# A change to a kernel

A Trainium2 kernel in raw Bass. Each change is traced through the code before it is run; then its result is given, and at the end why.

## The inputs

From the reference program:

~~~python
D_MODEL = 1024
BATCH = 1
SEQ = 512
DEPTH = 2
HEAD_DIM = 64
ROPE_THETA = 10000.0
EPS = 1e-6
NEG_INF = -1e30
Q_BLOCK = 128
MLA_HEADS = 8
MLA_Q_RANK = 256
MLA_KV_RANK = 128
MLA_NOPE_DIM = 64
MLA_ROPE_DIM = 32
MLA_V_DIM = 64
DIL_PATTERNS = ((128, 1), (512, 4), (2048, 16))
DIL_HEADS_PER_GROUP = 4
DIL_HEADS = DIL_HEADS_PER_GROUP * len(DIL_PATTERNS)
BAND_BLOCK = 128
NA_HEADS = 8
NA_KH = 8
NA_KW = 16
GRID_W = 64
N_BRANCH = 3
D_FF = -(-(8 * D_MODEL) // (3 * 256)) * 256
A_COLS = MLA_Q_RANK + MLA_KV_RANK + MLA_ROPE_DIM
B_COLS = 3 * DIL_HEADS * HEAD_DIM
C_COLS = 3 * NA_HEADS * HEAD_DIM
G_COLS = N_BRANCH * D_MODEL
IN_COLS = A_COLS + B_COLS + C_COLS + G_COLS
IN_SPLITS = (MLA_Q_RANK, MLA_Q_RANK + MLA_KV_RANK, A_COLS, A_COLS + B_COLS, A_COLS + B_COLS + C_COLS)
A_OUT = MLA_HEADS * MLA_V_DIM
B_OUT = DIL_HEADS_PER_GROUP * HEAD_DIM
C_OUT = NA_HEADS * HEAD_DIM
ATTN_W = D_MODEL // 2
N_Q_HEADS = ATTN_W // HEAD_DIM
N_KV_HEADS = N_Q_HEADS // 4
def setup_inputs(seed=0):
    out = dict(first_inputs(seed))
    for name, value in second_inputs(seed + 1).items():
        if name != "x":
            out[name + "_2"] = value
    return out
def setup_inputs(seed=0):
    import zlib
    import numpy as np
    out = dict(_drawn_inputs(seed))
    spreads = {}
    factors = {'g_mix': 8.0,
     'g_q': 8.0,
     'g_kv': 8.0,
     'rpb': 4.804,
     'g_ffn': 5.306,
     'g_final': 5.468,
     'b_ada_2': 8.0,
     'q_gain_2': 8.0,
     'k_gain_2': 8.0,
     'ln_b_2': 3.899}
    for name, (base, spread) in spreads.items():
        noise = np.random.default_rng([zlib.crc32(name.encode()), seed]).standard_normal(out[name].shape)
        drawn = base * np.exp(spread * noise) if base else spread * noise
        out[name] = __import__('jax').numpy.asarray(drawn.astype(out[name].dtype))
    for name, factor in factors.items():
        out[name] = (out[name] * factor).astype(out[name].dtype)
    return out
~~~

## The kernel

This version passes the check below. Parts that the changes do not touch are left out, as marked.

~~~python
from contextlib import ExitStack, contextmanager
import numpy as np
import concourse.bass as bass
from concourse import mybir
F32 = mybir.dt.float32
F32R = mybir.dt.float32r
ALU = mybir.AluOpType
ACT = mybir.ActivationFunctionType
AX_X = mybir.AxisListType.X
P = 128
T = 512
D = 1024
DC = D // P
DEPTH = 2
NQB = T // P
HALF_T = T // 2 + 2
HD = 64
EPS = 1e-6
LN_EPS = 1e-5
NEG = -1e30
THETA = 10000.0
# ... lines 22 to 25 left out
A_SCALE = (NOPE + ROPE) ** -0.5
# ... lines 27 to 56 left out
    def next(self, n=1):
        self.k += n
        return self.base + self.k
    def now(self):
        return self.base + self.k
# ... lines 62 to 64 left out
        before = [(c.base, c.k) for c, _ in counts]
# ... lines 66 to 72 left out
def build(nc, d):
    ctx = ExitStack()
    with ctx:
# ... lines 76 to 83 left out
        def own(name, shape, dt=F32):
            return at(name, shape, room(4 * int(np.prod(shape[1:]))), dt)
        TILE = 4 * T
# ... lines 87 to 97 left out
        s32 = at("s32", [P, DC, T], scr)
# ... lines 99 to 107 left out
        cvy = at("cvy", [P, T], scr + 10 * TILE)
# ... lines 109 to 121 left out
        lnsq = at("lnsq", [P, DC, T], hd)
# ... lines 123 to 135 left out
        prob = own("prob", [P, 2, 768])
        pt = own("pt", [P, 2, 768])
# ... lines 138 to 148 left out
        rope = own("rope", [P, 2, T])
# ... lines 150 to 155 left out
        k_rest = [at("k_rest0", [P, T], places[10], F32R), at("k_rest1", [P, T], tab_at, F32R)]
        cst = own("cst", [P, 2 * P + 4])
        ident, perm16 = cst[:, 0:P], cst[:, P:2 * P]
        ones, headsel = cst[:, 2 * P:2 * P + 1], cst[:, 2 * P + 2:2 * P + 4]
        v1_all = own("v1_all", [P, DEPTH + 1, N_V1])
        v1 = own("v1", [P, N_V1])
# ... lines 162 to 167 stand in the diff
        mod_all = own("mod_all", [P, DEPTH, ADA_UNITS])
        var = own("var", [P, 40])
        std = own("std", [P, 40])
        rs = own("rs", [P, 40])
        nt = own("nt", [P, 40])
        negmax = own("negmax", [P, 4])
        rhead = own("rhead", [P, 8])
        den = own("den", [P, 2, 8])
        rden = own("rden", [P, 8])
        one = own("one", [P, 1])
        inv = own("inv", [P, 2], F32R)
        inv_d, inv_p = inv[:, 0:1].bitcast(F32), inv[:, 1:2].bitcast(F32)
        dummy = own("dummy", [P, 32])
        rdens = own("rdens", [P, T])
        ring_g = [*ring_3, rdens[:]]
        out_b, out_c = rdens[:, B_HEADS * HD:], flat[:, 4 * C_WIN:]
        ps = [ctx.enter_context(nc.psum_tensor(f"ps{b}", [P, T], F32)) for b in range(8)]
        def sem(name):
            return ctx.enter_context(nc.semaphore(name))
# ... lines 187 to 192 left out
        bank_free = [sem(f"bank_free{b}") for b in range(2)]
# ... lines 194 to 199 left out
        sq_ready = sem("sq_ready")
        sum_ready = sem("sum_ready")
        mean_done = sem("mean_done")
        pair_ready = sem("pair_ready")
        nsum_done = sem("nsum_done")
        var_ready = sem("var_ready")
        std_ready = sem("std_ready")
# ... lines 207 to 212 stand in the diff
        gl_ready = sem("gl_ready")
        silu_ready = sem("silu_ready")
        ff_ready = sem("ff_ready")
        ln_ready = sem("ln_ready")
        post_done = sem("post_done")
# ... lines 218 to 270 left out
        in_v1, in_cst, in_tab, in_fmix = sem("in_v1"), sem("in_cst"), sem("in_tab"), sem("in_fmix")
# ... lines 272 to 274 left out
        dve_step = sem("dve_step")
# ... lines 276 to 286 left out
        VA_DVE = NQB - VA_ACT
        UNITS_1 = (73, 72)
        AT_C = 16
        sqa = [ada_acc[:, 0, 0:T], ada_acc[:, 0, T:2 * T], ada_acc[:, 1, 0:T]]
        N_TAB = 5
        WARM = 18
# ... lines 293 to 299 stand in the diff
            split_n = [Count(), Count()]
            ud_n, ada_n = [Count(1), Count(1)], [Count(), Count()]
            ln_n, kv_n, rope_n, pb_n = Count(), Count(), Count(), Count()
            def load(s, src, cols=UNIT, wait=True):
                if wait:
                    sp.wait_ge(split[s], split_n[s].next())
# ... lines 306 to 314 left out
            with repeat(sp, DEPTH, [(split_n[0], UNITS_1[0]), (split_n[1], UNITS_1[1]), (rope_n, 3),
# ... lines 316 to 363 left out
            sp.wait_ge(in_rope, 16 * (DEPTH + 1))
# ... lines 365 to 394 left out
        def _(pool):
            land_n, hi_n = [Count(), Count()], Count()
            done_n = [Count(), Count()]
            step_n, sq_n, ln_n, s_n, rhead_n = Count(), Count(), Count(), Count(), Count()
            pb_land_n, pb_done_n = Count(), Count()
            def cut(s, cols=UNIT):
                pool.wait_ge(landed[s], land_n[s].next(16))
                n = done_n[s].next()
                for first, free, made in ((0, half_used[s], half_split[s]), (HALF, unit_done[s], split[s])):
# ... lines 404 to 408 left out
                    pool.tensor_tensor(wlo[:, s, r], raw[:, s, r], whi[:, s, r].bitcast(F32),
                                       ALU.subtract).then_inc(made, 1)
            def cut_pb():
                pool.wait_ge(pb_landed, pb_land_n.next(16))
                pool.wait_ge(pb_done, pb_done_n.next())
                pool.tensor_tensor(whi_pb[:], raw_pb[:], one[:, 0:1].to_broadcast([P, 2 * P]), ALU.mult).then_inc(hi_made, 1)
                pool.wait_ge(hi_made, hi_n.next())
                pool.tensor_tensor(wlo_pb[:], raw_pb[:], whi_pb[:].bitcast(F32), ALU.subtract).then_inc(pb_split, 1)
            mk_n = Count()
            def ada(parts):
                for third, first, end in parts:
# ... lines 420 to 422 left out
                    for c in range(first, end):
# ... lines 424 to 428 left out
                        else:
                            pool.tensor_tensor(raw[:, s, :], raw[:, s, :], factor, ALU.mult).then_inc(ada_step, 1)
                            pool.wait_ge(ada_step, step_n.next())
                            pool.tensor_tensor(acc, acc, raw[:, s, :], ALU.add).then_inc(ada_used[s], 1)
            def pair_sums(src, ready, count):
                for c in range(0, DC - 2, 2):
                    pool.wait_ge(ready, count.next(2))
                    pool.tensor_tensor(lnsq[:, c], src[:, c], src[:, c + 1], ALU.add).then_inc(pair_ready, 1)
                count.next(2)
            def centre_far():
                pool.wait_ge(mean_kept, mk_n.next())
                for c in range(NEAR, DC):
                    pool.tensor_tensor(s32[:, c, :], x[:, c, :], cvu[:], ALU.subtract).then_inc(far_centred, 1)
# ... lines 442 to 446 left out
            with repeat(pool, DEPTH, [(land_n[0], (UNITS_1[0] + 12) * 16), (land_n[1], (UNITS_1[1] + 12) * 16),
# ... lines 448 to 456 left out
                pool.wait_ge(in_tab, 16 * N_TAB)
# ... lines 458 to 465 left out
                        for k in range(4):
                            cut(k % 2)
                        cut_pb()
                pairs(DC // 2)
                for part, n in enumerate(FF_PARTS):
# ... lines 471 to 483 stand in the diff
                    share = ring_g[i % len(ring_g)]
                    pool.wait_ge(rhead_ready, rhead_n.next())
                    pool.tensor_tensor(share, share, rhead[:, i % 8:i % 8 + 1].to_broadcast([P, T]),
                                       ALU.mult).then_inc(pn_ready, 1)
                cut(1)
                pairs(DC // 2 - 1)
                sq_n.next(DC)
            centre_far()
        @block.tensor
        def _(pe):
# ... lines 494 to 496 left out
            sum_n, rs_n, h_n, pair_n, gl_n = Count(), Count(), Count(), Count(), Count()
# ... lines 498 to 520 left out
            def unit(s, n, moving, rest, m=P, each=None, halfway=None, bank=None):
                if bank is None:
                    pe.wait_ge(bank_free[s], free_n[s].next())
# ... lines 524 to 553 left out
            def token_sums(chunks, bank=6, col=0, waits=None, first=True, last=True):
                for c, src in enumerate(chunks):
                    if waits:
                        pe.wait_ge(*waits[c])
                    for blk in range(NQB):
                        done = nc.tensor.matmul(ps[bank][:, col + blk:col + blk + 1], src[:, blk * P:(blk + 1) * P],
                                                ones, start=(first and c == 0 and blk == 0),
                                                stop=(last and c == len(chunks) - 1), skip_group_check=True)
                return done
            def spread(vals, col, bank):
                for blk in range(NQB):
                    last = nc.tensor.matmul(ps[bank][:, blk * P:(blk + 1) * P],
                                            vals[:, col + blk:col + blk + 1].to_broadcast([P, P]), ident,
                                            start=True, stop=True)
                return last
            def square_sums():
                pe.wait_ge(in_cst, 16)
                return token_sums([sq_sum[:]], waits=[(sum_ready, sum_n.next())])
            def spread_rs(bank=7):
                pe.wait_ge(rs_ready, rs_n.next())
                spread(rs, 0, bank).then_inc(rsb_done, 1)
# ... lines 575 to 667 left out
            with repeat(pe, DEPTH, [(split_n[0], UNITS_1[0]), (split_n[1], UNITS_1[1]), (free_n[0], 55), (free_n[1], 55),
# ... lines 669 to 673 left out
                h_hi, h_lo = h[:, 0:DC], h[:, DC:2 * DC]
# ... lines 675 to 677 left out
                square_sums().then_inc(nsum_done, 1)
# ... lines 679 to 686 left out
                def v_units(pairs_of_v, starts, banks, outputs=None, fill=lambda k: None, bank_read=lambda: None):
                    def turn_v(s):
                        pe.wait_ge(bank_free[s], free_v[s].next())
# ... lines 690 to 729 left out
                unit(0, DC, h_hi, h_lo, halfway=lambda: token_sums(sqa[2:3], bank=7).then_inc(nsum_done, 1))
                pe.wait_ge(fin_done, fin_n.now() + 2)
                pe.wait_ge(b_split, bs_n.next(2))
                pe.wait_ge(rs_ready, rs_n.next())
                spread(rs, AT_C, 6)
                spread(rs, AT_C + NQB, 7).then_inc(rsb_done, 1)
# ... lines 736 to 805 left out
                spread(rs, 0, 5).then_inc(rsb_done, 1)
# ... lines 807 to 821 left out
                pe.wait_ge(bank_free[1], free_n[1].now() + 1)
# ... lines 823 to 828 left out
                def c_scores(b, hh, bank):
                    if b == 0 and hh in (4, 6):
                        pe.wait_ge(bank_free[hh // 2 - 2], free_n[hh // 2 - 2].now() + 1)
# ... lines 832 to 848 left out
                with repeat(pe, DC // 2, [(split_n[0], 4), (split_n[1], 4), (gl_n, 6), (pr_n, 6), (pb_n, 2)]):
                    for e in range(2):
                        for k in range(4):
# ... lines 852 to 855 left out
                            if k < 3:
                                pe.wait_ge(gl_ready, gl_n.next())
                                tiles(k, s, DC, h_hi, h_lo).then_inc(unit_done[s], 1)
# ... lines 859 to 869 left out
                for part, n in enumerate(FF_PARTS):
                    if part == 0:
                        unit(0, DC, h_hi, h_lo, each=chunk_by_chunk(h_ready, h_n, DC), bank=2)
                        unit(1, DC, h_hi, h_lo, halfway=lambda: square_sums().then_inc(nsum_done, 1), bank=3)
# ... lines 874 to 881 left out
            sq_n = Count(SQ_1)
            def keep_clock(passes):
                for _ in range(passes):
                    nc.tensor.matmul(ps[2][:], inv[:, 0:1].to_broadcast([P, P]), y[:, 0, :], start=True, stop=True)
            def chunk_sums(src, ready, count):
                pair, done = pair_n.now(), count.now()
                pair_n.next(3)
                count.next(DC)
                return ([(lnsq[:, 2 * i], pair_ready, pair + i + 1) for i in range(3)]
                        + [(src[:, c], ready, done + c + 1) for c in (DC - 2, DC - 1)])
            def mean_of(parts, bank, column=inv_d, between=()):
                for i, (part, sm, count) in enumerate(parts):
                    if i < len(between):
                        keep_clock(between[i])
                    pe.wait_ge(sm, count)
                    last = nc.tensor.matmul(ps[bank][:], column.to_broadcast([P, P]), part, start=(i == 0),
                                            stop=(i == len(parts) - 1))
                last.then_inc(mean_done, 1)
            def norm_of_squares(between):
                parts = chunk_sums(lnsq, sq_ready, sq_n)
                for i, (part, sm, count) in enumerate(parts):
                    if i < len(between):
                        keep_clock(between[i])
                    sums = token_sums([part], bank=4, waits=[(sm, count)], first=(i == 0), last=(i == len(parts) - 1))
                sums.then_inc(nsum_done, 1)
                keep_clock(6)
                pe.wait_ge(rs_ready, rs_n.next())
                spread(rs, 0, 7).then_inc(rsb_done, 1)
            ln_n = Count()
# ... lines 911 to 926 stand in the diff
                    norm_of_squares((16, 2, 2))
                keep_clock(6)
                h_n.next(DC)
                def head_sums(t):
                    pe.wait_ge(bank_free[t % 2], free_0[t % 2] + t // 2 + 1)
                    for blk in range(NQB):
                        last = nc.tensor.matmul(ps[6][:, 10 * blk + 2 * t:10 * blk + 2 * t + 2],
                                                sqt[:, t, blk * P:(blk + 1) * P], headsel, start=True, stop=True)
                    return last
                free_0 = [free_n[s].now() + 1 for s in range(2)]
                two_units(DC, h_hi, h_lo, chunk_by_chunk(h_ready, h_n, DC), (2, 3))
                for t in range(2, 6):
                    unit(t % 2, DC, h_hi, h_lo)
# ... lines 940 to 942 left out
                unit(0, DC, h_hi, h_lo)
                head_sums(4).then_inc(nsum_done, 1)
                pe.wait_ge(bank_free[1], free_0[1] + 3)
# ... lines 946 to 948 left out
                unit(1, DC, h_hi, h_lo)
                pairs(3, DC, h_hi, h_lo)
                pe.wait_ge(rs_ready, rs_n.next())
                def q_spread(t):
                    for blk in range(NQB):
                        for e in range(2):
                            col = 10 * blk + 2 * t + e
                            last = nc.tensor.matmul(ps[2 + t % 2][HD * e:HD * e + HD, blk * P:(blk + 1) * P],
                                                    rs[:, col:col + 1].to_broadcast([P, HD]), ident,
# ... lines 958 to 978 left out
                def channel_transforms():
                    pe.wait_ge(rope_in, 32)
                    for i in range(8):
                        t, blk = i // 4, i % 4
# ... lines 983 to 990 left out
                def gates_read():
                    pe.wait_ge(ch_used, chu_n.next(2))
                    for b in range(2):
                        pe.wait_ge(bank_free[b], free_n[b].now() + 1)
# ... lines 995 to 1026 left out
                token_sums([lnsq[:, 0]], bank=6, last=False)
                pe.wait_ge(bank_free[1], free_n[1].now() + 1)
                nc.tensor.matmul(ps[5][:], inv_d.to_broadcast([P, P]), x[:, DC - 1, :], start=False,
                                 stop=True).then_inc(mean_done, 1)
                token_sums([x[:, DC - 1, :]], bank=4, first=False)
                pe.wait_ge(sq_ready, sq_n.next(DC))
                token_sums([lnsq[:, DC - 1]], bank=6, first=False).then_inc(nsum_done, 1)
                nc.tensor.matmul(ps[3][:], inv_d.to_broadcast([P, P]), tmp[2], start=True, stop=False)
                nc.tensor.matmul(ps[3][:], inv_d.to_broadcast([P, P]), x[:, DC - 1, :], start=False,
                                 stop=True).then_inc(mean_twin, 1)
                keep_clock(2)
                pe.wait_ge(rs_ready, rs_n.next())
                spread(rs, 0, 7).then_inc(rsb_done, 1)
        @block.scalar
        def _(act):
            ud_n = [Count(1), Count(1)]
            free_n = [Count(1), Count(1)]
            var_n, hn_n, fin_n, post_n, gl_n, ff_n = Count(), Count(), Count(), Count(), Count(3), Count()
# ... lines 1045 to 1048 left out
            def copy_out(s, dst, src, scale=1.0, func=ACT.Copy, m=P):
                act.wait_ge(unit_done[s], ud_n[s].next())
                nc.scalar.activation(dst, src, func, scale=scale).then_inc(bank_free[s], 1)
            def root(cols, first=0):
                act.wait_ge(var_ready, var_n.next())
                nc.scalar.activation(std[:, first:first + cols], var[:, first:first + cols], ACT.Sqrt).then_inc(std_ready, 1)
            def lead_of(c, gain):
# ... lines 1056 to 1066 stand in the diff
                t_n.next(n)
                ahead = max(2, len(ring) - 1)
                chunks = cols // P
                def expo(i):
                    act.wait_ge(nm_ready, nm_n.next())
                    qb, hh = i // n_heads, i % n_heads
                    nc.scalar.activation(ring[i % len(ring)], src(i), ACT.Exp, bias=negmax[:, i % 4:i % 4 + 1],
                                         scale=1.0, accum_out=den[:, qb % 2, hh:hh + 1]).then_inc(p_ready, 1)
# ... lines 1075 to 1111 left out
            for t, name in ((tab_a, "tab_a"), (mask_b, "mask_b"), (cvec, "cvec"),
                            (gfin, "gfin"), (v2_all, "v2")):
                act.dma_start(t[:], d[name]).then_inc(in_tab, 16)
            with repeat(act, DEPTH, [(ud_n[0], UNITS_1[0]), (ud_n[1], UNITS_1[1]), (free_n[0], 55), (free_n[1], 55), (var_n, 3),
                                     (post_n, 10), (fin_n, 22), (proj_n, 8), (c_n, 3), (kv_n, KV_STEPS - 1), (nm_n, 80),
                                     (t_n, 80), (on_n, 12), (r_n, 12), (gl_n, 3 * DC), (m_n, DC), (ff_n, FF_TILES)]):
                def rope_tiles(scale, times):
                    with repeat(act, times, [(ud_n[0], 1), (ud_n[1], 1), (fin_n, 2)]):
                        for s in range(2):
                            act.wait_ge(fin_done, fin_n.next())
                            act.wait_ge(unit_done[s], ud_n[s].next())
                            for half in range(4):
                                to, frm = 32 * half, 32 * (half ^ 1)
                                last = nc.scalar.activation(ps[4 + s][to:to + 32, :], ps[s][frm:frm + 32, :], ACT.Copy,
                                                            scale=scale)
# ... lines 1127 to 1138 left out
                def latent(u):
                    act.wait_ge(unit_done[u % 2], ud_n[u % 2].next())
                    nc.scalar.activation(c3[:, u, :], ps[u % 2][:], ACT.Copy)
                    nc.scalar.activation(sqa[u], ps[u % 2][:], ACT.Square).then_inc(bank_free[u % 2], 1)
# ... lines 1143 to 1172 left out
                for i, bank in ((2, 3), (3, 4), (6, 7), (7, 1)):
                    act.wait_ge(proj_done, proj_n.now() + i + 1)
                    pair = i % 2 + i // 4 * 2
                    nc.scalar.activation(qa_[0:NOPE, 2 * pair, :], ps[bank][0:NOPE, :], ACT.Copy)
                    nc.scalar.activation(qa_[0:NOPE, 2 * pair + 1, :], ps[bank][NOPE:P, :], ACT.Copy).then_inc(nope_got, 1)
                proj_n.next(8)
                for pair in range(K_PAIRS):
# ... lines 1180 to 1182 left out
                    nc.scalar.activation(ka_[0:NOPE, 2 * pair + 1, :], ps[bank][NOPE:P, :], ACT.Copy,
                                         scale=A_SCALE).then_inc(kv_got, 1)
# ... lines 1185 to 1208 left out
                next_input(v1[:, DC:2 * DC])
                root(NQB)
                for part, n in enumerate(FF_PARTS):
                    with repeat(act, n, [(ud_n[0], 1), (ud_n[1], 1), (free_n[0], 1), (free_n[1], 1), (ff_n, 1)]) as j:
                        ud_n[0].next()
                        ud_n[1].next()
                        act.wait_ge(bank_free[0], free_n[0].next())
                        nc.scalar.activation(prob[:, 0, 0:T], tmp[1], ACT.Silu).then_inc(silu_ready, 1)
                        free_n[1].next()
                        act.wait_ge(ff_ready, ff_n.next())
                        nc.scalar.activation(y[:, bass.ds(j, 1), :].rearrange("p a t -> p (a t)"), tmp[0],
                                             ACT.Copy).then_inc(mhi_ready, 1)
                    for s in range(2):
# ... lines 1222 to 1235 stand in the diff
                    act.wait_ge(hn_ready, hn_n.next())
                    nc.scalar.activation(h[:, c, :], s32[:, c, :], ACT.Identity,
                                         bias=mod_all[:, lay, c:c + 1]).then_inc(hhi_ready, 1)
                for t, bank in enumerate((2, 3, 0, 1, 0)):
                    act.wait_ge(unit_done[t % 2], ud_n[t % 2].next())
                    nc.scalar.activation(qk2[:, t, :], ps[bank][:], ACT.Copy)
                    nc.scalar.activation(sqt[:, t, :], ps[bank][:], ACT.Square).then_inc(bank_free[t % 2], 1)
                copy_out(1, prob[:, 0, 0:T], ps[1][:])
                root(40)
# ... lines 1245 to 1264 left out
                def split_y2(t):
                    act.wait_ge(y2_ready, y2_n.next())
                    nc.scalar.activation(y[:, 4 + t, :], (cvy, ytmp, cvu, cvy)[t][:], ACT.Copy).then_inc(y2hi_ready, 1)
# ... lines 1268 to 1282 left out
                for m in range(DC):
                    act.wait_ge(bank_free[m % 2], free_n[m % 2].next())
                    if m == 0:
                        act.wait_ge(hn_ready, hn_n.next())
                    nc.scalar.activation(lnsq[:, m, :], x[:, m, :], ACT.Square).then_inc(sq_ready, 1)
# ... lines 1288 to 1290 left out
                for c in range(DC):
                    act.wait_ge(hn_ready, hn_n.next())
# ... lines 1293 to 1295 left out
        def _(dve):
# ... lines 1297 to 1299 left out
            nsum_n, std_n, rsb_n, hhi_n, rb_n = Count(), Count(), Count(), Count(), Count()
            post_n, proj_n, ch_n, fin_n = Count(10 * DEPTH), Count(), Count(), Count()
            s_n, t_n, o_n, p_n, r_n, yhi_n, bias_n = Count(), Count(), Count(), Count(), Count(), Count(), Count()
            adone_n, sq_n, pair_n, ln_n = Count(), Count(), Count(), Count()
# ... lines 1304 to 1307 left out
            def step(instruction):
                instruction.then_inc(dve_step, 1)
                dve.wait_ge(dve_step, st_n.next())
            def roots(cols, first=0, signal=True):
                r = slice(first, first + cols)
                dve.wait_ge(std_ready, std_n.next())
                step(nc.vector.reciprocal(rs[:, r], std[:, r]))
                step(nc.vector.tensor_tensor(nt[:, r], rs[:, r], rs[:, r], ALU.mult))
                step(nc.vector.scalar_tensor_tensor(out=nt[:, r], in0=nt[:, r], scalar=-0.5,
                                                    in1=var[:, r], op0=ALU.mult, op1=ALU.mult))
                last = nc.vector.scalar_tensor_tensor(out=rs[:, r], in0=nt[:, r], scalar=1.5, in1=rs[:, r],
                                                      op0=ALU.add, op1=ALU.mult)
                last.then_inc(rs_ready, 1) if signal else step(last)
# ... lines 1321 to 1323 left out
            def x_norm(cols):
                dve.wait_ge(nsum_done, nsum_n.next())
                variance(6, cols, 0, D, EPS).then_inc(var_ready, 1)
                roots(cols)
            def token_scale(bank):
                dve.wait_ge(rsb_done, rsb_n.next())
# ... lines 1330 to 1332 left out
            def rest(c, gain):
                dve.wait_ge(hhi_ready, hhi_n.next())
                nc.vector.scalar_tensor_tensor(out=h[:, DC + c, :], in0=x[:, c, :], scalar=gain[:, c:c + 1],
                                               in1=h[:, c, :].bitcast(F32), op0=ALU.mult, op1=ALU.subtract).then_inc(h_ready, 1)
            def square(c):
                dve.wait_ge(sq_ready, sq_n.next())
                if c > 0:
                    to = sq_sum[:] if c == DC - 1 else s32[:, 0, :]
                    added = nc.vector.tensor_tensor(to, s32[:, 0, :], s32[:, c, :], ALU.add)
                    added.then_inc(sum_ready, 1) if c == DC - 1 else step(added)
# ... lines 1343 to 1345 left out
            def add_x(first, m):
                chunk = x[:, bass.ds(m, 1), :].rearrange("p a t -> p (a t)")
                dve.wait_ge(unit_done[first], ud_n[first].next())
                nc.vector.tensor_tensor(chunk, ps[first][:], chunk, ALU.add).then_inc(bank_free[first], 1)
                free_n[first].next()
            def attention(n_heads, cols, maximum, move_pt, y_out, ring, slots, o_banks, out, r_bank, gated=False, between=None,
# ... lines 1352 to 1367 left out
                for i in range(n + 3):
# ... lines 1369 to 1406 left out
                    if i > 2 and (i - 2) % n_heads == 0:
# ... lines 1408 to 1410 left out
                        nc.vector.tensor_tensor(lo_, src, hi_.bitcast(F32), ALU.subtract).then_inc(y_ready, 1)
# ... lines 1412 to 1423 left out
            dve.wait_ge(sq_ready, sq_n.next(DC))
            nc.vector.tensor_reduce(sq_sum[:], s32[:].rearrange("p c t -> p t c"), AX_X, ALU.add).then_inc(sum_ready, 1)
            with repeat(dve, DEPTH, [(st_n, STEPS_1), (ud_n[0], UNITS_1[0]), (ud_n[1], UNITS_1[1]), (free_n[0], 55), (free_n[1], 55),
# ... lines 1427 to 1437 left out
                def b_rope(dst, first, times, scale=1.0):
                    with repeat(dve, times, [(free_n[0], 1), (free_n[1], 1), (swap_n[0], 1), (swap_n[1], 1),
                                             (turned_n, 2)]) as j:
                        for s in range(2):
                            dve.wait_ge(swapped[s], swap_n[s].next())
                            nc.vector.scalar_tensor_tensor(out=tmp[s], in0=ps[s][:], scalar=scale, in1=rope[:, 0, :],
                                                           op0=ALU.mult, op1=ALU.mult).then_inc(bank_free[s], 1)
                            nc.vector.tensor_tensor(ps[4 + s][:], ps[4 + s][:], rope[:, 1, :], ALU.mult).then_inc(half_turned, 1)
                            dve.wait_ge(bank_free[s], free_n[s].next())
                            dve.wait_ge(half_turned, turned_n.next())
                            to = dst[:, bass.ds(2 * j + (first + s), 1), :].rearrange("p a (f i) -> p (a i) f", f=4)
                            nc.vector.tensor_tensor(to, ps[4 + s][:].rearrange("p (i f) -> p i f", f=4),
                                                    tmp[s].rearrange("p (i f) -> p i f", f=4),
                                                    ALU.add).then_inc(fin_done, 1)
                def b_rest(src, lead, to):
                    dve.wait_ge(blead_ready, bl_n.next())
                    for hh in range(B_HEADS):
                        r = slice(HD * (hh % 2), HD * (hh % 2) + HD)
                        place, half = to(hh)
                        last = nc.vector.tensor_tensor(y[HD * half:HD * half + HD, place, :], src[r, hh // 2, :],
                                                       y[r, lead + hh, :].bitcast(F32), ALU.subtract)
# ... lines 1459 to 1465 left out
                for hh in range(B_HEADS):
                    zero = HD * (1 - hh % 2)
                    nc.vector.memset(y[zero:zero + HD, B_KREST[hh], :].bitcast(F32), 0.0)
                b_rest(kb_, B_K, lambda hh: (B_KREST[hh], hh % 2))
                b_rope(kb_, 4, 1)
# ... lines 1471 to 1476 stand in the diff
                                        ALU.mult).then_inc(bank_free[1], 1)
                free_n[1].next()
                def two(tile, first):
                    return tile[:, first:first + 2 * NQB].rearrange("p (a b) -> p a b", a=2)
                def for_both(tile):
                    return tile[:, 0:NQB].unsqueeze(1).to_broadcast([P, 2, NQB])
                dve.wait_ge(nsum_done, nsum_n.next())
                nc.vector.tensor_scalar(var[:, AT_C:AT_C + NQB], ps[6][:, 0:NQB], 1.0 / Q_RANK, None, ALU.mult)
                nc.vector.tensor_scalar(var[:, AT_C + NQB:AT_C + 2 * NQB], ps[7][:, 0:NQB], 1.0 / KV_RANK, None, ALU.mult)
                step(nc.vector.tensor_tensor(rs2[:], rs[:, 0:NQB], rs[:, 0:NQB], ALU.mult))
                step(nc.vector.tensor_tensor(two(var, AT_C), two(var, AT_C), for_both(rs2), ALU.mult))
                nc.vector.tensor_scalar(var[:, AT_C:AT_C + 2 * NQB], var[:, AT_C:AT_C + 2 * NQB], EPS, None,
                                        ALU.add).then_inc(var_ready, 1)
                roots(2 * NQB, AT_C, signal=False)
                nc.vector.tensor_tensor(two(rs, AT_C), two(rs, AT_C), for_both(rs), ALU.mult).then_inc(rs_ready, 1)
                dve.wait_ge(bank_free[1], free_n[1].now())
                step(nc.vector.tensor_tensor(krt[64:96, :], krt[64:96, :], prob_3[64:96, 0:T], ALU.add))
                nc.vector.scalar_tensor_tensor(out=krt[64:96, :], in0=krt[64:96, :], scalar=A_SCALE, in1=rsb[64:96, :],
                                               op0=ALU.mult, op1=ALU.mult)
                dve.wait_ge(rsb_done, rsb_n.next())
# ... lines 1497 to 1503 left out
                def v_scaled(times, order):
                    with repeat(dve, times, [(ud_n[0], 1), (ud_n[1], 1), (fin_n, 2)]):
                        for s in range(2):
# ... lines 1507 to 1510 left out
                            nc.vector.tensor_tensor(to, frm, by, ALU.mult).then_inc(bank_free[s], 1)
# ... lines 1512 to 1556 left out
                nc.vector.tensor_tensor(mod_all[:, bass.ds(lay, 1), :], ps[3][:, 0:ADA_UNITS].unsqueeze(1),
                                        v2_all[:, bass.ds(lay, 1), 0:ADA_UNITS], ALU.add).then_inc(mod_got, 1)
                dve.wait_ge(bias_in, bias_n.next(16))
                def c_queries(first):
                    for t in range(2):
# ... lines 1562 to 1564 left out
                        nc.vector.scalar_tensor_tensor(out=to, in0=frm, scalar=HD_SCALE, in1=by, op0=ALU.mult,
                                                       op1=ALU.mult).then_inc(bank_free[t], 1)
                def c_keys(first):
                    for t in range(2):
# ... lines 1569 to 1574 left out
                        last.then_inc(bank_free[t], 1)
# ... lines 1576 to 1588 left out
                with repeat(dve, DC // 2, [(ud_n[0], 4), (ud_n[1], 4), (sig_n, 6), (pr_n, 6), (mhi_n, 2), (st_n, 2), (pb_n, 2)]) as j:
                    for e in range(2):
# ... lines 1591 to 1604 left out
                        nc.vector.tensor_tensor(t1, t1, t2, ALU.add).then_inc(m_ready, 1)
                        dve.wait_ge(mhi_ready, mhi_n.next())
                        nc.vector.tensor_tensor(mg[:, bass.ds(2 * j + (DC + e), 1), :].rearrange("p a t -> p (a t)"), t1,
                                                mg[:, bass.ds(2 * j + e, 1), :].rearrange("p a t -> p (a t)").bitcast(F32),
                                                ALU.subtract).then_inc(mg_ready, 1)
# ... lines 1610 to 1626 left out
                def feed_forward(j, banks):
                    dve.wait_ge(unit_done[0], ud_n[0].next())
                    nc.vector.tensor_tensor(tmp[1], ps[banks[0]][:], rsb[:], ALU.mult).then_inc(bank_free[0], 1)
                    dve.wait_ge(unit_done[1], ud_n[1].next())
                    nc.vector.tensor_tensor(tmp[2], ps[banks[1]][:], rsb[:], ALU.mult).then_inc(bank_free[1], 1)
# ... lines 1632 to 1635 left out
                    dve.wait_ge(bank_free[1], free_n[1].next())
                    nc.vector.tensor_tensor(tmp[0], tmp[2], prob[:, 0, 0:T], ALU.mult).then_inc(ff_ready, 1)
                    dve.wait_ge(mhi_ready, mhi_n.next())
                    nc.vector.tensor_tensor(y[:, bass.ds(j + 8, 1), :].rearrange("p a t -> p (a t)"), tmp[0],
                                            y[:, bass.ds(j, 1), :].rearrange("p a t -> p (a t)").bitcast(F32),
                                            ALU.subtract).then_inc(mg_ready, 1)
                for part, n in enumerate(FF_PARTS):
# ... lines 1643 to 1649 left out
                        residual()
                    else:
                        residual_and_input(gnext[:])
            scales = mod_all[:, :, DC:3 * DC]
            nc.vector.tensor_scalar(scales, scales, 1.0, None, ALU.add).then_inc(mod_ready, 1)
            mean_n, far_n = Count(), Count()
# ... lines 1656 to 1684 stand in the diff
                dve.wait_ge(rsb_done, rsb_n.next())
                for c in range(DC + 2):
                    if c < DC:
                        nc.vector.scalar_tensor_tensor(out=s32[:, c, :], in0=s32[:, c, :], scalar=mod[:, DC + c:DC + c + 1],
                                                       in1=ps[7][:], op0=ALU.mult, op1=ALU.mult).then_inc(hn_ready, 1)
                    if c >= 2:
                        dve.wait_ge(hhi_ready, hhi_n.next())
                        nc.vector.scalar_tensor_tensor(out=h[:, DC + c - 2, :], in0=s32[:, c - 2, :],
                                                       scalar=mod[:, c - 2:c - 1], in1=h[:, c - 2, :].bitcast(F32),
                                                       op0=ALU.add, op1=ALU.subtract).then_inc(h_ready, 1)
                if lay == 0:
                    dve.wait_ge(rsb_done, rsb_n.next())
                    for c in range(DC):
                        nc.vector.scalar_tensor_tensor(out=x[:, c, :], in0=x[:, c, :], scalar=gfin[:, c:c + 1],
# ... lines 1699 to 1705 stand in the diff
                dve.wait_ge(post_done, post_n.next())
                nc.vector.tensor_copy(v2[:], ps[7][:].rearrange("p (c e) -> p c e", e=P)).then_inc(fin_done, 1)
                def q_rest(t):
                    dve.wait_ge(qhi_ready, qhi_n.next())
                    for g in range(2):
                        r, other = slice(HD * g, HD * g + HD), slice(HD * (1 - g), HD * (1 - g) + HD)
# ... lines 1712 to 1716 left out
                        last = nc.vector.tensor_tensor(lo_, qk2[r, t, :], hi_.bitcast(F32), ALU.subtract)
                    last.then_inc(q_split, 1)
                conv_out = (cvy[:], ytmp[:])
                def convolution(t):
                    w = [vec[:, 42 + 3 * t + j:43 + 3 * t + j] for j in range(3)]
                    out = conv_out[t]
                    step(nc.vector.tensor_tensor(cvu[:], aux[:, 4 + t, :], aux[:, 2 + t, :], ALU.mult))
                    step(nc.vector.tensor_scalar(out, cvu[:], w[1], None, ALU.mult))
                    step(nc.vector.scalar_tensor_tensor(out=out[:, 1:T], in0=cvu[:, 0:T - 1], scalar=w[0],
                                                        in1=out[:, 1:T], op0=ALU.mult, op1=ALU.add))
                    step(nc.vector.scalar_tensor_tensor(out=out[:, 0:T - 1], in0=cvu[:, 1:T], scalar=w[2],
                                                        in1=out[:, 0:T - 1], op0=ALU.mult, op1=ALU.add))
                    step(nc.vector.tensor_tensor(out, out, aux[:, 6 + t, :], ALU.mult))
                for t in range(6):
                    if t == 2:
                        for s in range(2):
                            dve.wait_ge(bank_free[s], free_n[s].now() + 7)
# ... lines 1734 to 1740 left out
                    if t >= 1:
# ... lines 1742 to 1745 left out
                        nc.vector.tensor_tensor(tile, tile, tmp[t % 2], ALU.add).then_inc(fin_done, 1)
# ... lines 1747 to 1749 left out
                def put_y(t, src):
                    dve.wait_ge(y2hi_ready, y2hi_n.next())
                    nc.vector.tensor_tensor(y[:, 12 + t, :], src, y[:, 4 + t, :].bitcast(F32),
                                            ALU.subtract).then_inc(y2_done, 1)
                for t in range(2):
                    dve.wait_ge(bank_free[t], free_n[t].now() + 10)
# ... lines 1756 to 1758 left out
                def channel_parts(head_factor):
                    for i in range(8):
                        t, blk = i // 4, i % 4
# ... lines 1762 to 1774 left out
                for t in range(2):
# ... lines 1776 to 1778 left out
                    nc.vector.tensor_tensor(fou[:, t, mid + 1:T], ps[2 + t][:, mid - 1:0:-1], odd[:, t, mid - 1:0:-1],
                                            ALU.subtract).then_inc(fou_ready, 1)
# ... lines 1781 to 1789 left out
                for m in range(DC):
# ... lines 1791 to 1797 left out
                    if m >= 2:
                        added = nc.vector.tensor_tensor(tmp[2], x[:, 0, :] if m == 2 else tmp[2], x[:, m - 1, :], ALU.add)
                        added.then_inc(sum_ready, 1) if m == DC - 1 else step(added)
                        dve.wait_ge(sq_ready, sq_0 + m)
                        added = nc.vector.tensor_tensor(lnsq[:, 0, :], lnsq[:, 0, :], lnsq[:, m - 1, :], ALU.add)
                        added.then_inc(sum_ready, 1) if m == DC - 1 else step(added)
# ... lines 1804 to 1806 left out
                    resid.then_inc(bank_free[m % 2], 1)
                    if m == 1:
                        step(nc.vector.tensor_tensor(x[:, 0, :], x[:, 0, :], ps[5][:], ALU.subtract))
                        nc.vector.memset(dummy[:, 13:14], 0.0).then_inc(hn_ready, 1)
# ... lines 1811 to 1814 left out
                dve.wait_ge(nsum_done, nsum_n.next())
# ... lines 1816 to 1818 left out
                nc.vector.tensor_tensor(var[:, first], var[:, first], nt[:, second], ALU.subtract).then_inc(var_ready, 1)
# ... lines 1820 to 1824 left out
                dve.wait_ge(rsb_done, rsb_n.next())
                for c in range(DC):
                    if c >= NEAR:
                        dve.wait_ge(far_centred, far_n.next())
                    nc.vector.scalar_tensor_tensor(out=s32[:, c, :], in0=s32[:, c, :], scalar=vec[:, 24 + c:25 + c],
                                                   in1=ps[7][:], op0=ALU.mult, op1=ALU.mult).then_inc(hn_ready, 1)
def tables():
    f = np.float32
    pos = np.arange(T, dtype=f)
    def angles(dim):
        inv = np.power(f(THETA), -np.arange(0, dim, 2, dtype=f) / f(dim)).astype(f)
# ... lines 1836 to 1843 left out
    inv = (f(1.0) / np.power(f(THETA), np.arange(0, half, 2, dtype=f) / f(half))).astype(f)
# ... lines 1845 to 1861 left out
        first = np.clip(qc - 8, 0, GRID - 16)
# ... lines 1863 to 1880 left out
def kernel(**inputs):
# ... lines 1882 to 1889 left out
    def blocks(first, n, width=P):
# ... lines 1891 to 1925 left out
    arrays = dict(
# ... lines 1927 to 1938 left out
        gfin=column(a["g_final"]), cvec=column(a["c_2"][0]),
# ... lines 1940 to 1949 left out
~~~

## The check

Each version is built for the chip and then run in the instruction-level simulator with its race detector on. The run must end, and the outputs must be finite and agree with the reference within bounds. A version can fail by a data race, a semaphore race, a deadlock, NaN or inf, wrong values, a read of memory that it has not written, or a refusal by the build. The simulator fills memory that was never written with NaN and refuses most reads of bytes that still belong to an earlier tile.

## Change 1, to the kernel above

~~~diff
--- before.py
+++ after.py
@@ -162,6 +162,7 @@
         gnext = own("gnext", [P, DC])
         rs2 = own("rs2", [P, NQB])
         gfin = own("gfin", [P, DC])
+        g_last = own("g_last", [P, 2])
         v2_all = own("v2_all", [P, DEPTH, N_V2])
         qg8 = own("qg8", [P, 1])
         cvec = own("cvec", [P, DC])
@@ -207,6 +208,8 @@
         rs_ready = sem("rs_ready")
         rsb_done = sem("rsb_done")
         hn_ready = sem("hn_ready")
+        usq_ready, fmean_kept = sem("usq_ready"), sem("fmean_kept")
+        USQ_0 = DC * (DEPTH - 1)
         hhi_ready = sem("hhi_ready")
         h_ready = sem("h_ready")
         rsb_ready = sem("rsb_ready")
@@ -293,7 +296,6 @@
         CH_BANKS = (5, 7, 6)
         SQ_1 = DC * (2 * DEPTH + 1)
         EARLY_ADA = 3
-        FIRST_ORDER = [1, 2, 3, 4, 5, 6, 7, 0]
         block = ctx.enter_context(nc.Block())
         @block.sync
         def _(sp):
@@ -471,13 +473,16 @@
                     pairs(n)
                     pairs(DC // 2, n * P)
             sq_n.next(SQ_1)
+            for c in range(0, DC - 2, 2):
+                pool.wait_ge(usq_ready, USQ_0 + c + 2)
+                pool.tensor_tensor(lnsq[:, c], lnsq[:, c], lnsq[:, c + 1], ALU.add).then_inc(pair_ready, 1)
             for lay in range(DEPTH):
                 cut(0)
                 cut(1)
                 if lay > 0:
                     centre_far()
                     pair_sums(x, ln_ready, ln_n)
-                pair_sums(lnsq, sq_ready, sq_n)
+                    pair_sums(lnsq, sq_ready, sq_n)
                 pairs(IN2_UNITS // 2 - 1)
                 cut(0)
                 for i in range(NQB * 8):
@@ -911,16 +916,31 @@
             for lay in range(DEPTH):
                 h_hi, h_lo = h[:, 0:DC], h[:, DC:2 * DC]
                 if lay == 0:
-                    for c in range(DC):
-                        if c == DC - 1:
-                            keep_clock(8)
+                    for c in range(DC - 2):
                         pe.wait_ge(h_ready, h_n.next())
                         nc.tensor.matmul(ps[5][:], inv[:, 0:1].to_broadcast([P, P]), h_hi[:, c, :], start=(c == 0), stop=False)
-                        last = nc.tensor.matmul(ps[5][:], inv[:, 0:1].to_broadcast([P, P]), h_lo[:, c, :], start=False,
-                                                stop=(c == DC - 1))
+                        nc.tensor.matmul(ps[5][:], inv[:, 0:1].to_broadcast([P, P]), h_lo[:, c, :], start=False, stop=False)
+                    h_n.next(2)
+                    for e in range(2):
+                        pe.wait_ge(bank_free[e], free_n[e].now() + 1)
+                        last = nc.tensor.matmul(ps[5][:], g_last[:, e:e + 1].to_broadcast([P, P]), x[:, DC - 2 + e, :],
+                                                start=False, stop=(e == 1))
                     last.then_inc(mean_done, 1)
+                    pair = pair_n.now()
+                    pair_n.next(3)
+                    token_sums([lnsq[:, 2 * i] for i in range(3)], bank=4, last=False,
+                               waits=[(pair_ready, pair + i + 1) for i in range(3)])
+                    token_sums([lnsq[:, c] for c in (DC - 2, DC - 1)], bank=4, first=False, last=False,
+                               waits=[(usq_ready, USQ_0 + c + 1) for c in (DC - 2, DC - 1)])
                     square_sums().then_inc(nsum_done, 1)
-                    norm_of_squares((10, 4, 6))
+                    pe.wait_ge(fmean_kept, 1)
+                    for blk in range(NQB):
+                        last = nc.tensor.matmul(ps[4][:, NQB + blk:NQB + blk + 1], cvy[0:1, blk * P:(blk + 1) * P],
+                                                ones[0:1, :], start=False, stop=(blk == NQB - 1), skip_group_check=True)
+                    last.then_inc(nsum_done, 1)
+                    keep_clock(6)
+                    pe.wait_ge(rs_ready, rs_n.next())
+                    spread(rs, 0, 7).then_inc(rsb_done, 1)
                     spread(rs, NQB, 5).then_inc(rsb_done, 1)
                 else:
                     mean_of(chunk_sums(x, ln_ready, ln_n), 3, between=(18, 2, 2))
@@ -1056,11 +1076,14 @@
                 nc.scalar.activation(h[:, c, :], x[:, c, :], ACT.Copy, scale=gain[:, c:c + 1]).then_inc(hhi_ready, 1)
             def squared(c):
                 nc.scalar.activation(s32[:, c, :], x[:, c, :], ACT.Square).then_inc(sq_ready, 1)
-            def next_input(gain):
+            def next_input(gain, scaled_too=False):
                 for c in range(DC):
                     act.wait_ge(bank_free[c % 2], free_n[c % 2].next())
                     lead_of(c, gain)
                     squared(c)
+                    if scaled_too:
+                        nc.scalar.activation(lnsq[:, c, :], x[:, c, :], ACT.Square,
+                                             scale=gfin[:, c:c + 1]).then_inc(usq_ready, 1)
             def attention(n_heads, cols, src, move_pt, y_out, ring, slots, r_bank, gated=False, between=None, group=2):
                 n = NQB * n_heads
                 t_0 = t_n.now()
@@ -1222,14 +1245,15 @@
                         ud_n[s].next(DC // 2)
                         if part < 2:
                             free_n[s].next(DC // 2)
-                next_input(gnext[:])
+                act.wait_ge(in_tab, 16 * N_TAB)
+                next_input(gnext[:], scaled_too=True)
             for lay in range(DEPTH):
-                for k in range(DC):
-                    act.wait_ge(hn_ready, hn_n.next())
-                    c = FIRST_ORDER[k] if lay == 0 else k
-                    nc.scalar.activation(lnsq[:, k, :], s32[:, c, :], ACT.Square).then_inc(sq_ready, 1)
-                    if lay == 0 and k == 3:
-                        root(NQB, NQB)
+                if lay == 0:
+                    root(NQB, NQB)
+                else:
+                    for c in range(DC):
+                        act.wait_ge(hn_ready, hn_n.next())
+                        nc.scalar.activation(lnsq[:, c, :], s32[:, c, :], ACT.Square).then_inc(sq_ready, 1)
                 root(NQB)
                 act.wait_ge(mod_ready, 1)
                 for c in range(DC):
@@ -1471,6 +1495,7 @@
                 ud_n[0].next(8)
                 free_n[0].next()
                 dve.wait_ge(in_tab, 16 * N_TAB)
+                nc.vector.tensor_scalar(g_last[:], gfin[:, DC - 2:DC], 1.0 / D, None, ALU.mult)
                 dve.wait_ge(unit_done[1], ud_n[1].next(8))
                 nc.vector.tensor_tensor(krt[64:96, :], ps[1][0:32, :], tab_a[0:32, 0, :], ALU.mult)
                 nc.vector.tensor_tensor(prob_3[64:96, 0:T], ps[1][32:64, :], tab_a[32:64, 1, :],
@@ -1656,29 +1681,37 @@
             for lay in range(DEPTH):
                 vec, mod = v2_all[:, lay, :], mod_all[:, lay, :]
                 first, second = slice(0, NQB), slice(NQB, 2 * NQB)
-                def input_chunk(c):
-                    if lay == 0:
-                        return nc.vector.scalar_tensor_tensor(out=s32[:, c, :], in0=x[:, c, :], scalar=gfin[:, c:c + 1],
-                                                              in1=ps[5][:], op0=ALU.mult, op1=ALU.subtract)
-                    return nc.vector.tensor_tensor(s32[:, c, :], x[:, c, :], ps[3][:], ALU.subtract)
+                def final_centred(c):
+                    return nc.vector.scalar_tensor_tensor(out=s32[:, c, :], in0=x[:, c, :], scalar=gfin[:, c:c + 1],
+                                                          in1=ps[5][:], op0=ALU.mult, op1=ALU.subtract)
                 dve.wait_ge(mean_done, mean_n.next())
-                for k in range(DC):
-                    if lay == 0 and k == 3:
-                        dve.wait_ge(nsum_done, nsum_n.next())
-                        nc.vector.tensor_scalar(var[:, second], ps[6][:, first], 1.0 / D, EPS, ALU.mult,
-                                                ALU.add).then_inc(var_ready, 1)
-                    if lay == 0 and k == 5:
-                        roots(NQB, NQB, signal=False)
-                        step(nc.vector.tensor_tensor(rs2[:], rs[:, second], rs[:, second], ALU.mult))
-                    input_chunk(FIRST_ORDER[k] if lay == 0 else k).then_inc(hn_ready, 1)
-                dve.wait_ge(nsum_done, nsum_n.next())
                 if lay == 0:
-                    step(nc.vector.scalar_tensor_tensor(out=var[:, first], in0=ps[4][:, first], scalar=1.0 / D,
-                                                        in1=rs2[:], op0=ALU.mult, op1=ALU.mult))
+                    nc.vector.tensor_copy(cvy[0:1, :], ps[5][0:1, :]).then_inc(fmean_kept, 1)
+                    for c in range(1, 4):
+                        final_centred(c)
+                    dve.wait_ge(nsum_done, nsum_n.next())
+                    nc.vector.tensor_scalar(var[:, second], ps[6][:, first], 1.0 / D, EPS, ALU.mult,
+                                            ALU.add).then_inc(var_ready, 1)
+                    final_centred(4)
+                    roots(NQB, NQB, signal=False)
+                    step(nc.vector.tensor_tensor(rs2[:], rs[:, second], rs[:, second], ALU.mult))
+                    for c in range(5, 7):
+                        final_centred(c)
+                    dve.wait_ge(nsum_done, nsum_n.next())
+                    nc.vector.tensor_scalar(nt[:, first], ps[4][:, second], 1.0, None, ALU.mult)
+                    step(nc.vector.tensor_scalar(var[:, first], ps[4][:, first], 1.0 / D, None, ALU.mult))
+                    step(nc.vector.tensor_tensor(nt[:, first], nt[:, first], nt[:, first], ALU.mult))
+                    step(nc.vector.tensor_tensor(var[:, first], var[:, first], nt[:, first], ALU.subtract))
+                    step(nc.vector.tensor_tensor(var[:, first], var[:, first], rs2[:], ALU.mult))
                     nc.vector.tensor_scalar(var[:, first], var[:, first], LN_EPS, None, ALU.add).then_inc(var_ready, 1)
+                    final_centred(7)
                     roots(NQB, signal=False)
                     nc.vector.tensor_tensor(rs[:, first], rs[:, first], rs[:, second], ALU.mult).then_inc(rs_ready, 1)
+                    step(final_centred(0))
                 else:
+                    for c in range(DC):
+                        nc.vector.tensor_tensor(s32[:, c, :], x[:, c, :], ps[3][:], ALU.subtract).then_inc(hn_ready, 1)
+                    dve.wait_ge(nsum_done, nsum_n.next())
                     nc.vector.tensor_scalar(var[:, first], ps[4][:, first], 1.0 / D, LN_EPS, ALU.mult,
                                             ALU.add).then_inc(var_ready, 1)
                     roots(NQB)
@@ -1699,7 +1732,8 @@
                                                        in1=ps[5][:], op0=ALU.mult, op1=ALU.mult)
                     dve.wait_ge(rope_in, 32)
                 step(nc.vector.tensor_scalar(qg8[:], vec[:, 40:41], HD_SCALE, None, ALU.mult))
-                sq_n.next(DC)
+                if lay > 0:
+                    sq_n.next(DC)
                 dve.wait_ge(nsum_done, nsum_n.next())
                 variance(6, 40, 0, HD, EPS).then_inc(var_ready, 1)
                 roots(40)
~~~

### Trace

**1. Hunks in order.**
- Adds SBUF tile `g_last` [128, 2].
- Adds semaphores `usq_ready` and `fmean_kept`, with `USQ_0` = 8*(2-1) = 8.
- Drops `FIRST_ORDER`.
- Pool: three in-place adds on `lnsq` before the layer loop, gated by `usq_ready`. `pair_sums(lnsq, ...)` now runs only for `lay > 0`.
- PE, `lay == 0`: the mean goes into `ps[5]` from six h chunks plus two x chunks. Squares go to `ps[4]` columns 0–3, the transposed mean to columns 4–7, then the two spreads.
- ACT: `next_input` gains a third activation into `lnsq`, and there is a new wait on `in_tab`. The lay 0 squares are gone.
- DVE: writes `g_last`. The lay 0 block is rewritten around `final_centred`, `cvy`, `nt` and `var`. `sq_n.next(DC)` becomes conditional.

**2. `usq_ready` values.** `next_input(gnext[:], scaled_too=True)` stands inside `repeat(act, DEPTH, ...)`, so it runs twice and adds 8 per pass. The first pass reaches 8 and the second 16. Pool waits 8+c+2: 10, 12, 14 for c = 0, 2, 4. PE waits 8+c+1: 15 and 16 for c = 6, 7. Only second-pass squares meet these values. Each square is ordered after its x chunk by `act.wait_ge(bank_free[c % 2], ...)`. `gfin` is covered by `act.wait_ge(in_tab, 16 * N_TAB)` = 80, from five loads of 16. The values are right.

**3. Earlier writes to `lnsq`.** `lnsq` lies at `hd`, whose other tenants are in left-out lines. Whether ACT's earlier write meets a live tenant cannot be settled from the print, so no fault is claimed.

**4. `g_last`.** Is it written before PE reads it? DVE computes `gfin[:, DC - 2:DC]` times 1/D after its own `in_tab` wait, in each layer pass. PE reads it after waiting on `h_ready` and `bank_free` increments that later DVE instructions make. Those later waits close it.

**5. The x chunks on PE.** The wait is `bank_free[e] >= free_n[e].now() + 1`. The last units are m = 6 in bank 0 and m = 7 in bank 1. `now()` is the value the last unit waited for, so +1 is its evacuation, which is `add_x` writing x[6] or x[7]. `head_sums` uses the same arithmetic. `h_n` advances 6 + 2 = 8, as before. The two operands are both fp32, and the group's one `start` is at c = 0.

**6. `ps[4]` accumulation.** `token_sums(..., first=True)` sets `start` only at its first matmul. The Trainium skill's PSUM page states that this clears the bits of the whole 2 KiB bank over the quadrants written, which is all four for M = 128. Columns 1–3, and later columns 4–7 with `start=False`, therefore find clear bits and overwrite. The mean transpose has K = 1: `cvy[0:1, 128 columns]` against `ones[0:1, :]` gives [128, 1], which is a legal shape. `cvy` row 0 comes from `ps[5]` and is signalled by `fmean_kept` = 1, which PE waits for. The values hold.

**7. `nsum_done` and `var_ready`.** In lay 0's rewritten block PE signals `nsum_done` twice: from `square_sums`, then from the transposed mean. DVE waits twice. In that block DVE gives `var_ready` twice, and ACT runs `root(NQB, NQB)` then `root(NQB)`. `roots` waits on `std_ready` twice. PE's `fmean_kept` wait needs only the DVE copy, which precedes both DVE waits. No cycle appears.

**8. Counts of removed waits.** Lay 0 no longer increments `sq_ready` through ACT. Pool, PE and DVE no longer advance for it: `norm_of_squares` and `pair_sums` run only in lay 1, and DVE's `next` is guarded. `hn_ready` loses 8 increments in lay 0, and ACT loses 8 waits. The remaining 8 come from the scaling loop. Counts agree.

**9. Arithmetic.** `var` becomes E[(g x)^2] - mean^2, times `rs2`, plus LN_EPS. `nt` is read from `ps[4]` before being squared, and the `step` between them orders it. This matches the variance of the centred, scaled input. Cancellation is not evidently large here.

**10. Readers of `ps[5]`.** `final_centred` has `in1=ps[5][:]`. Chunks 1–3, 4, 5–6 and 7 all come before the instruction that signals `rs_ready`. Chunk 0 does not:
`nc.vector.tensor_tensor(rs[:, first], ...).then_inc(rs_ready, 1)` and then `step(final_centred(0))`.
When does PE next write `ps[5]`? Its lines are `pe.wait_ge(rs_ready, rs_n.next())`, `spread(rs, 0, 7).then_inc(rsb_done, 1)`, `spread(rs, NQB, 5).then_inc(rsb_done, 1)`. The second spread writes all 512 columns of `ps[5]`, on 128 partitions, with `start=True`.

**11. Could anything order those two?** PE's last wait before that write is `rs_ready`, which is raised by the instruction before chunk 0's. `final_centred(0)` increments only `dve_step`, which PE is not shown to wait on, and no line stands between the two spreads. The spread into `ps[7]` merely delays PE by four matmuls and is no semaphore. In the old text every `input_chunk` came before `rs_ready`, so the same wait covered all the reads. Now the read of `ps[5]` by DVE and the write by PE are unordered. The PSUM page of the Trainium skill also calls a TensorE write and a VectorE read of one bank and quadrant at once a collision, with colliding reads returning wrong data.

**12. Remaining places.** The `s32` scaling loop reads chunk 0 after a `step`. Chunks 1–7 are followed by later `step` waits on the same engine. The later reader of `ps[5]`, the `x` scaling, waits for `rsb_done`. These close.

**13. Weighing.** The unordered pair on `ps[5]` exists on every schedule, because no semaphore path joins it. The unseen tenants of `hd` are the only other doubt. The forecast is that the race detector will report `spread(rs, NQB, 5)` against `final_centred(0)`. Wrong values in chunk 0 could only follow from that.

Verdict before the run: it fails with a data race (chance of passing: 5 in 100).

### Result

The version failed with a data race.

~~~text
PsumBankConflict: PSUM bank conflict (core 0): PE WRITE(ps5) and the earlier DVE READ(ps5) both use PSUM bank 5, partitions 0-31, and nothing orders them: the earlier instruction is DVE instruction #1184 and engine PE is only synchronized with DVE instructions through #1183.
Prior Instruction I-12205 : DVE TensorScalarPtr out=[dt.float32@s32_58_set:[[4096, 128], [1, 512]]] in=[dt.float32@x_49_set:[[4096, 128], [1, 512]], dt.float32@gfin_118_set:[[8, 128], [1, 1]], dt.float32@ps5_set:[[512, 128], [1, 512]]] op0=AluOpType.mult reverse0=False op1=AluOpType.subtract reverse1=False apply_transpose=False is_tensor_scalar_addr=False is_scalar_tensor_tensor=True is_tensor_tensor_scan=False negate_second_output=False  update:S[dve_step]++1
Current Instruction I-6123 :  PE Matmult out=[dt.float32@ps5_set:[[512, 128], [1, 128]]] in=[dt.float32@cst_113_set:[[260, 128], [1, 128]], dt.float32@rs_126_set+4:[[40, 128], [0, 128]]] start_tensor_calc=True stop_tensor_calc=True tile_size=(128, 128) tile_position=(0, 0) 
~~~

## Trying a fix

Steps 10 and 11 found this. DVE instruction #1184 is `step(final_centred(0))`, reading `ps5`; #1183 raises `rs_ready`, the last that PE has synchronized with. The PE write is `spread(rs, NQB, 5)`. Chunk 0's read can be put before that increment; placed beside chunk 7, it needs no new semaphore.

~~~diff
--- before.py
+++ after.py
@@ -1706,7 +1706,7 @@
                     nc.vector.tensor_scalar(var[:, first], var[:, first], LN_EPS, None, ALU.add).then_inc(var_ready, 1)
                     final_centred(7)
+                    step(final_centred(0))
                     roots(NQB, signal=False)
                     nc.vector.tensor_tensor(rs[:, first], rs[:, first], rs[:, second], ALU.mult).then_inc(rs_ready, 1)
-                    step(final_centred(0))
                 else:
                     for c in range(DC):
~~~

All reads of `ps[5]` by `final_centred` now stand before the `rs_ready` increment that PE awaits. The number of `dve_step` increments is unchanged, and the `step` still follows every centred chunk before the scaling loop reads `s32`. No wait of ACT or PE depends on the moved instruction in a new way. The remaining risk is a later fault that the stop hid, or lost precision in E[(g x)^2] minus the squared mean; both look small. Chance of passing: 86 in 100.

The patched version passed the check.

The run confirms that the order passes with `step(final_centred(0))` ahead of the `rs_ready` increment; it was not run on a chip. The patch cures the fault and keeps the change; chunk 0 is now centred before `roots` and so before PE's two spreads. The forecast's "No wait of ACT or PE depends on the moved instruction in a new way" is false: PE's `rs_ready` wait now covers chunk 0's read. Directly before the `rs_ready` instruction would serve too.

## Why change 1 failed

The deciding rule is that a wait orders only what was issued up to the instruction that gave the increment; `step` holds back DVE alone. The message shows it, and the Trainium skill's PSUM page agrees that two engines on one bank and quadrant must be ordered. Before the change every `input_chunk` preceded `rs_ready`.

The fault can matter on a chip: the page says such a collision raises an error and colliding reads mostly return wrong data. Whether the two overlap in time there is not run.

The trace in hindsight. The forecast was right, and steps 10 and 11 decided it. Recounted: `USQ_0` = 8, Pool waits 10, 12 and 14, PE waits 15 and 16, `h_n` 6 + 2 = 8, and four spread matmuls of 128 columns; all agree. Step 8 is worded too widely: in lay 0 ACT still increments `sq_ready` in its later loop over `m`, and besides the scaling loop `hn_ready` still gets the `dummy` memset's increment and those of the last loop over `c`. Only the eight early increments of each are gone, with their waits, so its conclusion that the counts agree stands. Step 3 rested on left-out lines about the tenants of `hd`; the patched version keeps those `lnsq` writes and passed, so that doubt is settled for the simulator only. The same pass supports steps 2, 4 to 7 and 9, and the conclusion of step 8. The trace named no separate second fault; the wrong values of chunk 0 that it mentions would follow from this one.

To carry over. When a change moves an access behind the instruction that signals another engine, check what that engine does after the wait to the same bytes, or in PSUM to the same bank and quadrant: the signal covers only what was issued up to it, so a conflicting access needs some other ordering.
